# A change to a kernel

A Trainium2 kernel in raw Bass. Each change is traced through the code before it is run; then its result is given, and at the end why.

## The inputs

From the reference program:

~~~python
D_MODEL = 1024
BATCH = 1
SEQ = 512
DEPTH = 2
EPS = 1e-6
ROPE_BASE = 10000.0
MASK_VALUE = -1e30
LOG_FLOOR = 1e-20
HG_HEADS = 4
HG_DK = 128
HG_DV = 128
HG_WIDTH = HG_HEADS * HG_DV
HG_CHUNK = 64
MLA_HEADS = 8
MLA_D_NOPE = 64
MLA_D_ROPE = 32
MLA_D_V = 64
MLA_D_C = 256
MLA_D_CQ = 768
MLA_WIDTH = MLA_HEADS * MLA_D_V
MLA_Q_BLOCK = 128
RET_HEADS = 4
RET_DK = 64
RET_DV = 128
RET_WIDTH = RET_HEADS * RET_DV
RET_CHUNK = 128
IN_SIZES = (
    HG_HEADS * HG_DK, HG_HEADS * HG_DK, HG_WIDTH, HG_WIDTH,
    MLA_D_CQ, MLA_D_C, MLA_D_ROPE, MLA_WIDTH,
    RET_HEADS * RET_DK, RET_HEADS * RET_DK, RET_WIDTH, RET_WIDTH,
    D_MODEL, D_MODEL, D_MODEL,
)
D_IN = sum(IN_SIZES)
kernel_name = "hybrid_hgrn2_mla_retention_block"
_drawn_inputs = setup_inputs
def setup_inputs(seed: int = 0) -> dict:
    key = jax.random.key(seed)
    ks = jax.random.split(key, 20)
    f32 = jnp.float32
    def nrm(k, shape, fan_in):
        return jax.random.normal(k, shape, f32) * (fan_in ** -0.5)
    def gain(k, shape):
        return 1.0 + 0.01 * jax.random.normal(k, shape, f32)
    return {
        "x": jax.random.normal(ks[0], (BATCH, SEQ, D_MODEL), f32),
        "c": jax.random.normal(ks[1], (BATCH, D_MODEL), f32),
        "positions": jnp.broadcast_to(jnp.arange(SEQ, dtype=jnp.int32), (BATCH, SEQ)),
        "norm_g": gain(ks[2], (DEPTH, D_MODEL)),
        "w_mod": 0.5 * nrm(ks[3], (DEPTH, D_MODEL, 3 * D_MODEL), D_MODEL),
        "b_mod": 0.01 * jax.random.normal(ks[4], (DEPTH, 3 * D_MODEL), f32),
        "w_in": nrm(ks[5], (DEPTH, D_MODEL, D_IN), D_MODEL),
        "hg_lb_logits": 0.5 * jax.random.normal(ks[6], (DEPTH, HG_HEADS * HG_DK), f32),
        "hg_onorm_g": gain(ks[7], (DEPTH, HG_DV)),
        "mla_g_cq": gain(ks[8], (DEPTH, MLA_D_CQ)),
        "mla_w_uq": nrm(ks[9], (DEPTH, MLA_D_CQ, MLA_HEADS * (MLA_D_NOPE + MLA_D_ROPE)), MLA_D_CQ),
        "mla_g_ckv": gain(ks[10], (DEPTH, MLA_D_C)),
        "mla_w_ukv": nrm(ks[11], (DEPTH, MLA_D_C, MLA_HEADS * (MLA_D_NOPE + MLA_D_V)), MLA_D_C),
        "w_pa": nrm(ks[12], (DEPTH, HG_WIDTH, D_MODEL), HG_WIDTH),
        "w_pb": nrm(ks[13], (DEPTH, MLA_WIDTH, D_MODEL), MLA_WIDTH),
        "w_pc": nrm(ks[14], (DEPTH, RET_WIDTH, D_MODEL), RET_WIDTH),
        "w_out": nrm(ks[15], (DEPTH, D_MODEL, D_MODEL), D_MODEL),
        "final_g": gain(ks[16], (D_MODEL,)),
    }
def setup_inputs(seed=0):
    import zlib
    import numpy as np
    out = dict(_drawn_inputs(seed))
    spreads = {}
    factors = {'norm_g': 8.0,
     'b_mod': 5.592,
     'hg_lb_logits': 8.0,
     'hg_onorm_g': 8.0,
     'mla_g_cq': 8.0,
     'mla_w_uq': 2.892,
     'mla_g_ckv': 8.0,
     'final_g': 5.726}
    for name, (base, spread) in spreads.items():
        noise = np.random.default_rng([zlib.crc32(name.encode()), seed]).standard_normal(out[name].shape)
        drawn = base * np.exp(spread * noise) if base else spread * noise
        out[name] = __import__('jax').numpy.asarray(drawn.astype(out[name].dtype))
    for name, factor in factors.items():
        out[name] = (out[name] * factor).astype(out[name].dtype)
    return out
~~~

## The kernel

This version passes the check below. Parts that the changes do not touch are left out, as marked.

~~~python
from contextlib import ExitStack
import concourse.bass as bass
import numpy as np
from concourse import mybir
F32 = mybir.dt.float32
F32R = mybir.dt.float32r
BF16 = mybir.dt.bfloat16
I32 = mybir.dt.int32
U32 = mybir.dt.uint32
ACT = mybir.ActivationFunctionType
ALU = mybir.AluOpType
AX = mybir.AxisListType
P = 128
D_MODEL, SEQ, DEPTH = 1024, 512, 2
DT = D_MODEL // P
CH = SEQ // P
HG_HEADS, HG_DK = 4, 128
MLA_HEADS, NOPE, ROPE, MLA_DV, D_C, D_CQ = 8, 64, 32, 64, 256, 768
RET_HEADS, RET_DK, RET_DV = 4, 64, 128
CQT, CKT = D_CQ // P, D_C // P
EPS = 1e-6
MLA_SCALE = float(NOPE + ROPE) ** -0.5
# ... lines 23 to 28 left out
MOD_RING = 6
# ... lines 30 to 42 left out
NORM_TILES = {"cq_norm": range(CQT // 2), "cq_rest": range(CQT // 2, CQT), "ckv_norm": range(CKT)}
MERGES = ("ma", "mb", "mc")
# ... lines 45 to 48 left out
             ("m", 7), ("p", 3)]
    return [(k + b, j) for k, j in order]
def tiles_of(item):
    kind = item[0]
# ... lines 53 to 59 stand in the diff
        return [(CKT, CH * P, 0, CH * P)]
    if kind == "rv":
        return [(DT // CH, CH * P, 0, CH * P)]
    return [(DT, P, 0, P)]
def outs_of(item):
    return CH if item[0] == "mv" else len(tiles_of(item))
# ... lines 66 to 83 left out
def build_schedule(layer):
    s = [("norm",)]
    def item(kind, j):
        s.append(("item", kind, j))
# ... lines 88 to 104 left out
    for it in BATCH + [("cq", 1), ("cq", 2)]:
# ... lines 106 to 108 left out
        for kind, steps in zip(("f", "q", "i", "g"), hg_first(h)):
# ... lines 110 to 117 left out
    s += tail[3] + [("cq_norm",)]
    item("ckv", 1)
    s += [("hg_pv", h - 1), ("cq_rest",)]
    item("kr", 0)
    s += [("hg_rs", h - 1), ("hg_out", h - 1)]
    ma = merge_items("a")
    item(*ma[0])
# ... lines 125 to 137 stand in the diff
        s += [("mla_s", h, 3), ("mla_s", h, 2)]
        if h:
# ... lines 140 to 157 stand in the diff
            s += [("mla_pv", MLA_HEADS - 1), ("mla_rs", MLA_HEADS - 1), ("mla_y", MLA_HEADS - 1)]
        if it == ("rk", 1):
            s.append(("mla_lo", MLA_HEADS - 1))
    mb = merge_items("b")
    for h in range(RET_HEADS):
# ... lines 163 to 168 left out
        if h + 1 < RET_HEADS:
            s.append(("ret_out", h))
# ... lines 171 to 183 left out
ITEM_BASE = np.concatenate([[0], np.cumsum([elements_of(it) * P for it in ITEMS])]).astype(int).tolist()
# ... lines 185 to 188 left out
STREAM = ("st0", "st1")
BANKS = ("st0", "st1", "s0", "s1", "w0", "w1", "o", "misc")
def build_uses(layer):
    count = dict.fromkeys(BANKS, 0)
    uses = {}
    def use(bank, key):
        uses[key] = (bank, count[bank])
        count[bank] += 1
    out = 0
    for s in SCHEDULE[layer]:
        kind = s[0]
        if kind == "norm":
            use("misc", ("ssq",))
        elif kind == "item" and s[1] == "rv":
            if s[2] == 0:
                for t, b in enumerate(RV_BANK):
# ... lines 205 to 210 stand in the diff
                out += 1
        elif kind == "mm" and s[2] < 6:
            use(("s0", "s1")[s[2] % 2], ("lv", s[1], s[2]))
# ... lines 214 to 216 left out
        elif kind in ("hg_pv", "ret_pv"):
            use("o", (kind, s[1]))
        elif kind in ("hg_out", "ret_out", "cq_norm", "ckv_norm"):
            use("misc", s)
        elif kind == "hg_v":
            use("misc", s)
        elif kind == "mla_s":
# ... lines 224 to 233 left out
MOD_W = 512
# ... lines 235 to 237 left out
def add_mod_steps(layer):
# ... lines 239 to 247 left out
    for s in SCHEDULE[layer]:
        out.append(s)
        if s[0] == "item":
            n += 1
            if n <= first:
                continue
            while steps and len(steps) > (total - (n - first)) * (MOD_USED[layer] * (DT + 1)) / total:
                out.append(steps.pop(0))
    assert not steps
    return out
# ... lines 258 to 272 stand in the diff
            group = [s]
            ahead = i + len(BATCH) if layer == 0 and i < len(BATCH) else i + RING - 1
            if i < N_ITEMS and not (layer == 0 and RING - 1 <= i < len(BATCH)):
# ... lines 276 to 278 left out
        else:
            group.append(s)
    assert not later and not first and not split
# ... lines 282 to 301 left out
PAIRS = MLA_HEADS // 2
PER_LAYER = [{
# ... lines 304 to 309 left out
    "rstd_ready": 3 + HG_HEADS + RET_HEADS + MLA_HEADS,
    "gate_sig": GATES, "silu_done": GATES, "sigma_ready": 3 * DT,
    "hz_ln": HG_HEADS, "hz_u": HG_HEADS, "k_built": HG_HEADS, "log_f": HG_HEADS, "b_ready": HG_HEADS,
    "d_ready": 7 * HG_HEADS, "e_ready": 7 * HG_HEADS, "x_built": 7 * HG_HEADS,
    "o_sq_ready": HG_HEADS + RET_HEADS,
# ... lines 315 to 321 stand in the diff
    def __init__(self, layer, per_layer):
        self.layer, self.per_layer = layer, per_layer
        self.asked, self.own = {}, {}
    def bank_of(self, key):
        return USES[self.layer][key][0]
    def at(self, sem, k):
        self.asked[id(sem)] = max(k, self.asked.get(id(sem), 0))
        return sum(self.per_layer[id(sem)][:self.layer]) + k
    def new(self, sem, k):
        return self.asked.get(id(sem), 0) < k
    def use(self, banks, key):
        b, k = USES[self.layer][key]
        return self.at(banks[b], k + 1)
# ... lines 335 to 337 left out
def build(nc, x_t, positions, cst, decay, params_cur, params_nxt, w_stream, w_mod, w_mod_first, out_t):
    ctx = ExitStack()
    with ctx:
# ... lines 341 to 344 left out
        KB = 1024
# ... lines 346 to 362 left out
        t1, t2, y_t = sb("t1", [P, SEQ]), sb("t2", [P, SEQ]), sb("y_t", [P, SEQ])
        sq_sum = sb("sq_sum", [P, SEQ])
# ... lines 365 to 370 left out
        def at(name, offset, shape, dt=F32):
            return nc.alloc_sbuf_tensor_at(name, shape, dt, offset=arena + offset)
# ... lines 373 to 381 left out
        hg_v = at("hg_v", 71 * KB, [P, 2, CH, P])
# ... lines 383 to 387 left out
        mla_q, mla_kv = at("mla_q", 64 * KB, [P, 2, SEQ]), at("mla_kv", 68 * KB, [P, 2, SEQ])
# ... lines 389 to 437 left out
        bank = {n: ctx.enter_context(nc.psum_tensor("ps_" + n, [P, SEQ], F32)) for n in BANKS}
        per_layer = {}
        def signal(name):
            s = sem(name)
            per_layer[id(s)] = [p[name] for p in PER_LAYER]
            return s
        full = {n: signal("full_" + n) for n in BANKS}
        free = {n: signal("free_" + n) for n in BANKS}
        raw_in = [sem(f"raw_in{i}") for i in range(RING)]
        extra_in = [sem(f"extra_in{i}") for i in range(len(EXTRA))]
        mod_in = [signal(f"mod_in{i}") for i in range(2)]
        w_hi_ready = signal("w_hi_ready")
        w_lo_ready = signal("w_lo_ready")
        sq_sum_ready = sem("sq_sum_ready")
        act_link, dve_link = signal("act_link"), signal("dve_link")
        rstd_ready = signal("rstd_ready")
        norm_t, norm_hi, h_ready = signal("norm_t"), signal("norm_hi"), signal("h_ready")
        gate_sig, silu_done, sigma_ready = (signal(n) for n in ("gate_sig", "silu_done", "sigma_ready"))
        hz_ln, hz_u, k_built, log_f = (signal(n) for n in ("hz_ln", "hz_u", "k_built", "log_f"))
# ... lines 457 to 463 stand in the diff
        cur_in, nxt_in, lb_d_ready, lb_e_ready = (signal(n) for n in ("cur_in", "nxt_in", "lb_d_ready", "lb_e_ready"))
        mod_done = signal("mod_done")
        names = ("early_in", "const_in", "pos_in", "par_in", "cond_e", "cond_ready", "pro_link", "pro_mod_done",
# ... lines 467 to 472 left out
        pro_squares = (sq_sum[:], sq_t[:], sq_more[:, 0, :], sq_more[:, 1, :], y_t[:], t1[:], sq_more[:, 2, :], sq_more[:, 3, :])
# ... lines 474 to 481 left out
        def _(sp):
            def load(layer, i):
                n = elements_of(ITEMS[i])
                src = w_stream[layer, ITEM_BASE[i]:ITEM_BASE[i] + P * n].rearrange("(p n) -> p n", p=P)
                if layer == 0 and i in EXTRA:
                    sp.dma_start(raw_extra[:, EXTRA.index(i), 0:n], src).then_inc(extra_in[EXTRA.index(i)], 16)
# ... lines 488 to 492 left out
                sp.dma_start(raw[:, r % RING, 0:n], src).then_inc(raw_in[r % RING], 16)
# ... lines 494 to 508 left out
            for q in range(0, P, ROPE // 2):
                first = P - ROPE // 2 if q % (2 * ROPE) < ROPE else P - ROPE
                sp.dma_start(sin_mla[q:q + ROPE // 2, :], trig[first:first + ROPE // 2, :]).then_inc(tables_in, 16)
            for layer in range(DEPTH):
                for i in range(len(BATCH) if layer == 0 else 0, N_ITEMS):
                    load(layer, i)
                    if layer == 0 and i == len(BATCH) + RING:
                        sp.wait_ge(tables_in, TABLES_IN)
                        for q in (0, ROPE, 3 * ROPE):
                            sp.dma_start(trig[q:q + ROPE, :], trig[2 * ROPE:3 * ROPE, :]).then_inc(tables_mla, 16)
# ... lines 519 to 540 left out
        def _(pe):
            pe.wait_ge(early_in, 16)
            for layer in range(DEPTH):
# ... lines 544 to 552 left out
                def moving(kind, t, k):
                    if kind == "pa":
                        if e.new(y_ready, k + 1):
                            pe.wait_ge(y_ready, e.at(y_ready, k + 1))
                        return y_hi[:, k, :], y_lo[:, k, :]
                    if kind == "pb":
                        if e.new(y_ready, CH + k + 1):
                            pe.wait_ge(y_ready, e.at(y_ready, CH + k + 1))
                        return y_hi[:, k, :], y_lo[:, k, :]
                    if kind == "pc":
# ... lines 563 to 569 stand in the diff
                    if kind in ("mq", "mv"):
                        if e.new(cqn_ready, CQT + k + 1):
                            pe.wait_ge(cqn_ready, e.at(cqn_ready, CQT + k + 1))
                        return ckv_hi[:, k, :], ckv_lo[:, k, :]
# ... lines 574 to 592 left out
                def first_items():
                    behind = 3
# ... lines 595 to 614 left out
                def first_batch():
# ... lines 616 to 627 left out
                    for step in batch_order():
                        if step is not None:
                            first_step(*step)
                        elif j + 1 < DT:
                            j += 1
                            mod_columns(j)
# ... lines 634 to 644 stand in the diff
                            a = first + k * step
                            wh, wl = w_h[:, a:a + m], w_l[:, a:a + m]
                            nc.tensor.matmul(dst[0:m, :], wh, hi, start=(k == 0), stop=False)
                            nc.tensor.matmul(dst[0:m, :], wh, lo, start=False, stop=False)
                            last = nc.tensor.matmul(dst[0:m, :], wl, hi, start=False, stop=(k == nk - 1))
                        done(last, (it, t))
# ... lines 651 to 664 left out
                def retention_values(j):
# ... lines 666 to 679 left out
                    if j < CH - 1:
                        last.then_inc(rv_read, 1)
# ... lines 682 to 695 left out
                for s in SCHEDULE[layer]:
# ... lines 697 to 699 left out
                    elif kind == "norm":
                        pe.wait_ge(sq_sum_ready, layer)
                        column_sums(("ssq",), sq_sum[:])
                    elif kind == "item" and layer == 0 and s[1:] in BATCH:
                        continue
                    elif kind == "item":
                        if ITEM_AT[s[1:]] == 0:
                            first_items()
                        elif kind == "item" and s[1] == "mv":
                            values_item(s[1:])
# ... lines 710 to 716 stand in the diff
                    elif kind == "mm" and s[2] < 6:
                        h, n = s[1:]
                        pe.wait_ge(x_built, e.at(x_built, 7 * h + n + 1))
                        dst = take(("lv", h, n))
                        left, right = (hg_x[:, n % 2, :], hg_x[:, n % 2, :]) if n < 5 else (hg_x[:, 0, :], hg_x[:, 1, :])
                        for k in range(CH):
                            r = slice(k * P, (k + 1) * P)
# ... lines 724 to 739 left out
                    elif kind == "hg_pv":
                        h = s[1]
                        pe.wait_ge(free[e.bank_of(("hg_v", h))], e.use(free, ("hg_v", h)))
# ... lines 743 to 746 left out
                        weighted_values(s, lambda k: hg_v[:, h % 2, k, :], hg_at[h % 2])
                    elif kind in ("hg_out", "ret_out"):
                        pe.wait_ge(o_sq_ready, e.at(o_sq_ready, (0 if kind == "hg_out" else HG_HEADS) + s[1] + 1))
                        column_sums(s, (t2 if kind == "hg_out" else o_sq)[:])
                    elif kind in ("cq_norm", "ckv_norm"):
                        pe.wait_ge(cq_sum, e.at(cq_sum, CQT if kind == "cq_norm" else CQT + CKT))
                        column_sums(s, (sq_sum if kind == "cq_norm" else ckv_sum)[:])
                    elif kind == "mla_s":
# ... lines 755 to 764 stand in the diff
                        dst = take(s)
                        w = (qi + 1) * P
                        nc.tensor.matmul(dst[:, 0:w], mla_q[:, h % 2, qi * P:w], mla_kv[:, h % 2, 0:w],
                                         start=True, stop=False)
                        done(nc.tensor.matmul(dst[:, qi * P:w], ident_bf[:], neg_bf[:], start=False, stop=True), s)
                    elif kind == "mla_t":
                        h, qi = s[1:]
                        pe.wait_ge(free[e.bank_of(("mla_s", h, qi))], e.use(free, ("mla_s", h, qi)))
# ... lines 773 to 776 left out
                    elif kind == "mla_pv":
                        h = s[1]
                        pe.wait_ge(free[e.bank_of(("mla_t", h, 0))], e.use(free, ("mla_t", h, 0)))
                        pe.wait_ge(free[e.bank_of(("mla_t", h, 1))], e.use(free, ("mla_t", h, 1)))
                        pe.wait_ge(free[e.bank_of((("mv", 0), CH - 1))], e.use(free, (("mv", 0), CH - 1)))
                        weighted_values(s, lambda k: values_and_ones(h, k), mla_pt)
                    elif kind == "ret_s":
                        h, k = s[1:]
                        if e.new(ret_qk_ready, 4):
                            pe.wait_ge(ret_qk_ready, e.at(ret_qk_ready, 4))
# ... lines 787 to 804 left out
            nc.tensor.matmul(bank["misc"][:], ones, sq_sum[:], start=True, stop=True).then_inc(fin_sum, 1)
        @block.scalar
        def _(act):
# ... lines 808 to 812 left out
            A(cond_t[:], c("c"), ACT.Exp, scale=-1.0).then_inc(cond_e, 1)
# ... lines 814 to 818 left out
            for layer in range(DEPTH):
                e = Counter(layer, per_layer)
                gated = []
                def split(i):
# ... lines 823 to 828 left out
                    else:
                        r = RING_AT[layer, i]
                        act.wait_ge(raw_in[r % RING], 16 * (r // RING + 1))
                        if r >= RING and RING_ITEMS[r - RING][0] == layer:
                            it = ITEMS[RING_ITEMS[r - RING][1]]
                            if it[0] == "rv" and it[1] < CH - 1:
                                act.wait_ge(rv_read, e.at(rv_read, it[1] + 1))
# ... lines 836 to 838 left out
                    A(hi[:, 0:n], whole[:, 0:n], ACT.Copy).then_inc(w_hi_ready, 1)
                def rsqrt_of(key, width):
                    act.wait_ge(full[e.bank_of(key)], e.use(full, key))
                    src = bank[e.bank_of(key)]
                    A(rstd[:], src[:], ACT.Ln, scale=1.0 / width, bias=eps).then_inc(free[e.bank_of(key)], 1)
                    act.wait_ge(free[e.bank_of(key)], e.use(free, key))
                    A(rstd[:], rstd[:], ACT.Exp, scale=-0.5).then_inc(rstd_ready, 1)
                def gate(it):
# ... lines 847 to 855 left out
                    A(t_n, x_n, ACT.Exp, scale=-1.0).then_inc(act_link, 1)
# ... lines 857 to 859 left out
                    if it[0] in MERGES:
# ... lines 861 to 867 left out
                        A((sigma if mixer else sigma_a)[:, j % 3, :], t_n, ACT.Exp, scale=-1.0).then_inc(sigma_ready, 1)
                    else:
                        A(t_n, t_n, ACT.Exp, scale=-1.0).then_inc(gate_sig, 1)
                def copy_out(key, dst, src=None):
                    act.wait_ge(full[e.bank_of(key)], e.use(full, key))
                    src = bank[e.bank_of(key)] if src is None else src
                    A(dst, src[:], ACT.Copy).then_inc(free[e.bank_of(key)], 1)
                def item(it):
# ... lines 876 to 880 left out
                    if kind == "f":
                        act.wait_ge(free[e.bank_of((it, 0))], e.use(free, (it, 0)))
                        A(hz_b[:], hz_a[:], ACT.Exp, scale=-1.0).then_inc(act_link, 1)
# ... lines 884 to 886 left out
                        A(hz_c[:], hz_b[:], ACT.Exp, scale=-1.0).then_inc(act_link, 1)
                        act.wait_ge(act_link, e.made(act_link))
                        A(hz_c[:], hz_c[:], ACT.Ln, scale=one_lb[:, j:j + 1], bias=lb[:, j:j + 1]).then_inc(log_f, 1)
# ... lines 890 to 892 left out
                    elif kind in ("cq", "ckv"):
                        n = j if kind == "cq" else CQT + j
                        act.wait_ge(full[e.bank_of((it, 0))], e.use(full, (it, 0)))
                        src = bank[e.bank_of((it, 0))]
                        if n >= 1:
                            act.wait_ge(cq_sum, e.at(cq_sum, n))
                        A(sq_t[:], src[:], ACT.Square).then_inc(cq_sq, 1)
                        copy_out((it, 0), cq_raw[:, j, :] if kind == "cq" else ckv_raw[:, j, :], src)
                    elif kind == "kr":
                        act.wait_ge(full[e.bank_of((it, 0))], e.use(full, (it, 0)))
# ... lines 903 to 918 stand in the diff
                        copy_out((it, 0), sq_sum[:])
                    elif kind == "mv":
                        for t in range(CH):
                            copy_out((it, t), values_of(t), bank[e.bank_of((it, t))][:].rearrange("p (a b m) -> p a b m", a=PAIRS, b=2))
# ... lines 923 to 928 left out
                    elif kind == "pc":
                        for m in (2 * j, 2 * j + 1):
                            act.wait_ge(mg_t, e.at(mg_t, m + 1))
                            A(mg_hi[:, m, :], merged[:, m, :], ACT.Copy).then_inc(mg_hi_ready, 1)
# ... lines 933 to 943 left out
                for s in MIXERS_FIRST[layer]:
# ... lines 945 to 970 left out
                    elif kind == "hz" and s[2] == 1:
                        h = s[1]
                        act.wait_ge(hz_u, e.at(hz_u, h + 1))
                        A(hz_a[:], hz_a[:], ACT.Exp, scale=-1.0).then_inc(act_link, 1)
                        act.wait_ge(act_link, e.made(act_link))
                        A(hg_k[:, h % 2, :], hz_a[:], ACT.Copy, scale=one_lb[:, h:h + 1]).then_inc(k_built, 1)
# ... lines 977 to 980 left out
                    elif kind == "ex":
# ... lines 982 to 985 left out
                        elif n == 5:
                            act.wait_ge(x_built, e.at(x_built, 7 * h + 5))
                            A(hg_e[:, 0, :], hg_e[:, 1, :], ACT.Exp, scale=-1.0).then_inc(act_link, 1)
# ... lines 989 to 995 left out
                    elif kind == "hg_cross":
# ... lines 997 to 1000 left out
                        src = bank[e.bank_of(("cross0", h))]
# ... lines 1002 to 1004 left out
                        src = bank[e.bank_of(("cross1", h))]
                        copy_out(("cross1", h), hg_at[h % 2][:, 1, 2 * P:], src[:, 0:2 * P])
                    elif kind in ("hg_pv", "ret_pv"):
                        act.wait_ge(full[e.bank_of(s)], e.use(full, s))
                        src = bank[e.bank_of(s)]
                        A((t2 if kind == "hg_pv" else o_sq)[:], src[:], ACT.Square).then_inc(o_sq_ready, 1)
                    elif kind == "hg_rs":
                        rsqrt_of(("hg_out", s[1]), HG_DK)
                    elif kind in ("hg_out", "ret_out"):
# ... lines 1014 to 1017 left out
                        A((y_hi if kind == "hg_out" else yc_hi)[:, s[1], :], y_t[:], ACT.Copy).then_inc(y_hi_ready, 1)
                    elif kind in NORM_TILES:
# ... lines 1020 to 1022 left out
                        for j in NORM_TILES[kind]:
                            act.wait_ge(cqn_t, e.at(cqn_t, n0 + j + 1))
                            A(his[:, j, :], raws[:, j, :], ACT.Copy).then_inc(cqn_hi, 1)
                    elif kind == "mla_s":
# ... lines 1027 to 1031 left out
                        act.wait_ge(p_max, e.at(p_max, n + 1))
                        src = bank[e.bank_of(s)]
                        w = (qi + 1) * P
                        A(mla_p[:, qi % 2, 0:w], src[:, 0:w], ACT.Exp, bias=neg_max[:, qi:qi + 1]).then_inc(free[e.bank_of(s)], 1)
                    elif kind == "mla_t" and s[2] % 2 == 0:
                        h, qi = s[1:]
                        act.wait_ge(full[e.bank_of(s)], e.use(full, s))
                        src = bank[e.bank_of(s)]
# ... lines 1040 to 1043 left out
                    elif kind == "mla_rs":
                        h = s[1]
                        key = ("mla_pv", h)
                        own, other = (slice(0, MLA_DV), slice(MLA_DV, P))[::1 if h % 2 == 0 else -1]
                        act.wait_ge(full[e.bank_of(key)], e.use(full, key))
                        src = bank[e.bank_of(key)]
                        A(rstd[own, :], src[other, :], ACT.Ln).then_inc(act_link, 1)
                        act.wait_ge(act_link, e.made(act_link))
                        A(rstd[own, :], rstd[own, :], ACT.Exp, scale=-1.0).then_inc(rstd_ready, 1)
                    elif kind == "mla_y" and s[1] % 2 == 1:
                        pair = s[1] // 2
                        if pair == 0:
                            act.wait_ge(full[e.bank_of((("pa", DT // 2 - 1), 1))], e.use(full, (("pa", DT // 2 - 1), 1)))
                        act.wait_ge(y_t_ready, e.at(y_t_ready, CH + pair + 1))
                        A(y_hi[:, pair, :], y_t[:], ACT.Copy).then_inc(y_hi_ready, 1)
# ... lines 1059 to 1066 left out
            A(rstd[:], bank["misc"][:], ACT.Ln, scale=1.0 / D_MODEL, bias=eps).then_inc(fin_link, 1)
            act.wait_ge(fin_link, 1)
            A(rstd[:], rstd[:], ACT.Exp, scale=-0.5).then_inc(fin_rstd, 1)
        @block.vector
        def _(dve):
# ... lines 1072 to 1077 left out
            for layer in range(DEPTH):
# ... lines 1079 to 1084 left out
                def ret_rope(key, dst):
                    dve.wait_ge(full[e.bank_of(key)], e.use(full, key))
                    ps = bank[e.bank_of(key)]
# ... lines 1088 to 1096 left out
                    V.tensor_tensor(dst, t1[:], t2[:], ALU.add).then_inc(ret_qk_ready, 1)
                    dve.wait_ge(ret_qk_ready, e.made(ret_qk_ready))
                def mla_rope(t, blocks):
                    if 0 in blocks:
                        V.tensor_tensor(t1[:], t[:], trig[:], ALU.mult)
                    for n in blocks:
                        a = slice(n * ROPE, (n + 1) * ROPE)
                        b = slice((n ^ 1) * ROPE, ((n ^ 1) + 1) * ROPE)
                        last = V.tensor_tensor(t2[a, :], t[b, :], sin_mla[b, :], ALU.mult)
                    return last
# ... lines 1107 to 1120 left out
                def silu(it, dst, factor=1.0):
                    waiting.append((bounded(it), dst, factor))
# ... lines 1123 to 1129 left out
                def item(it):
# ... lines 1131 to 1156 left out
                    elif kind in ("pa", "pb", "pc"):
                        mixer = "abc".index(kind[1])
                        for t in range(2):
                            m = 2 * j + t
                            dve.wait_ge(full[e.bank_of((it, t))], e.use(full, (it, t)))
                            ps = bank[e.bank_of((it, t))]
                            dve.wait_ge(sigma_ready, e.at(sigma_ready, mixer * DT + m + 1))
                            dst = merged[:, m, :] if mixer == 0 else t1[:]
                            V.tensor_tensor(dst, ps[:], (sigma if mixer else sigma_a)[:, m % 3, :], ALU.mult).then_inc(free[e.bank_of((it, t))], 1)
                            dve.wait_ge(free[e.bank_of((it, t))], e.use(free, (it, t)))
                            if mixer == 1:
                                V.tensor_tensor(merged[:, m, :], merged[:, m, :], t1[:], ALU.add).then_inc(dve_link, 1)
                                dve.wait_ge(dve_link, e.made(dve_link))
                            elif mixer == 2:
                                V.tensor_tensor(merged[:, m, :], merged[:, m, :], t1[:], ALU.add).then_inc(mg_t, 1)
                                dve.wait_ge(mg_t, e.made(mg_t))
                        if mixer == 2:
# ... lines 1174 to 1186 stand in the diff
                        ret_rope((it, 0), (ret_q if kind == "rq" else ret_k)[:, j, :])
                    elif kind == "wo":
                        dve.wait_ge(full[e.bank_of((it, 0))], e.use(full, (it, 0)))
                        ps = bank[e.bank_of((it, 0))]
                        V.scalar_tensor_tensor(x[:, j, :], ps[:], gate[:, j:j + 1], x[:, j, :], ALU.mult, ALU.add).then_inc(free[e.bank_of((it, 0))], 1)
# ... lines 1192 to 1214 left out
                def level_exponents(h, n):
# ... lines 1216 to 1227 left out
                    elif n == 5:
                        bv = b.rearrange("p (c m) -> p c m", m=BASE)
                        V.tensor_tensor(centre[:], bv[:, :, 1], bv[:, :, 2], ALU.add).then_inc(dve_link, 1)
                        dve.wait_ge(dve_link, e.made(dve_link))
# ... lines 1232 to 1238 left out
                def level_operands(h, n):
# ... lines 1240 to 1263 left out
                    else:
                        def v(t):
                            return t.rearrange("p (c m) -> p c m", m=P)
                        V.tensor_tensor(hg_qc[:, :, 0:P], v(q[:, P:]), v(hg_e6[:, 1, :]), ALU.mult).then_inc(dve_link, 1)
                        dve.wait_ge(dve_link, e.made(dve_link))
                        V.tensor_scalar(hg_qc[:, 1, P:2 * P], hg_qc[:, 2, 0:P], g_last[:, 2:3], None, ALU.mult).then_inc(dve_link, 1)
                        dve.wait_ge(dve_link, e.made(dve_link))
                        V.tensor_scalar(hg_qc[:, 0, P:3 * P], hg_qc[:, 1, 0:2 * P], g_last[:, 1:2], None, ALU.mult).then_inc(dve_link, 1)
                        dve.wait_ge(dve_link, e.made(dve_link))
                        V.tensor_tensor(hg_kd[:], hg_e6[:, 0, :], k[:, 0:3 * P], ALU.mult).then_inc(x_built, 1)
                def level_select(h, n):
                    dve.wait_ge(full[e.bank_of(("lv", h, n))], e.use(full, ("lv", h, n)))
                    ps = bank[e.bank_of(("lv", h, n))]
# ... lines 1277 to 1282 left out
                    if n < 5:
# ... lines 1284 to 1287 left out
                        src = ps[:, 0:SEQ // 2].rearrange("p (c b m) -> p c b m", b=b, m=m)
# ... lines 1289 to 1300 left out
                def lower_bounds():
                    dve.wait_ge(cur_in, e.at(cur_in, 16))
                    lg = pc("logits").rearrange("p (l h) -> p l h", h=HG_HEADS)
                    V.tensor_tensor(lb_t[:], lg[:, 0, :], lg[:, 1, :], ALU.max).then_inc(dve_link, 1)
                    dve.wait_ge(dve_link, e.made(dve_link))
                    for i in range(2, DEPTH):
                        V.tensor_tensor(lb_t[:], lb_t[:], lg[:, i, :], ALU.max).then_inc(dve_link, 1)
                        dve.wait_ge(dve_link, e.made(dve_link))
# ... lines 1309 to 1311 left out
                    V.tensor_tensor(lb_t[:], lb_e[:, 0, :], lb_e[:, 1, :], ALU.add).then_inc(dve_link, 1)
                    dve.wait_ge(dve_link, e.made(dve_link))
                    for i in range(2, DEPTH):
                        V.tensor_tensor(lb_t[:], lb_t[:], lb_e[:, i, :], ALU.add).then_inc(dve_link, 1)
# ... lines 1316 to 1339 left out
                def mod_terms(j, first, last):
                    acc = bank["o"][:, (j % 2) * 2 * P:(j % 2 + 1) * 2 * P]
                    for k in range(first, last):
                        src, by = pro_w[:, j % MOD_RING, k, :], cond[:, k:k + 1]
# ... lines 1344 to 1391 left out
                for s in MIXERS_FIRST[layer]:
# ... lines 1393 to 1420 left out
                    elif kind in ("hg_out", "ret_out"):
# ... lines 1422 to 1424 left out
                        ps = bank["o"]
# ... lines 1426 to 1431 left out
                        V.tensor_tensor(y_t[:], y_t[:], hg_g[:, h % 2, :] if kind == "hg_out" else ret_g[:], ALU.mult).then_inc(y_t_ready, 1)
# ... lines 1433 to 1451 left out
                    elif kind == "kr_rope":
# ... lines 1453 to 1460 left out
                        mla_rope(k_rope, (2, 3)).then_inc(dve_link, 1)
                        dve.wait_ge(dve_link, e.made(dve_link))
                        V.tensor_tensor(mla_kv[0:NOPE, 1, :], t1[0:NOPE, :], t2[0:NOPE, :], ALU.add)
                        V.tensor_tensor(mla_kv[NOPE:P, 0, :], t1[NOPE:P, :], t2[NOPE:P, :], ALU.add).then_inc(k_ready, 1)
                        dve.wait_ge(k_ready, e.made(k_ready))
                    elif kind == "mla_s":
                        h, qi = s[1:]
                        dve.wait_ge(full[e.bank_of(s)], e.use(full, s))
                        ps = bank[e.bank_of(s)]
                        V.reduce_max(neg_max[:, qi:qi + 1], ps[:, 0:(qi + 1) * P], axis=AX.X, negate=True).then_inc(p_max, 1)
                        dve.wait_ge(p_max, e.made(p_max))
                    elif kind == "mla_t" and s[2] % 2 == 1:
                        h, qi = s[1:]
                        dve.wait_ge(full[e.bank_of(s)], e.use(full, s))
                        ps = bank[e.bank_of(s)]
                        if h >= 1:
                            dve.wait_ge(full[e.bank_of(("mla_pv", h - 1))], e.use(full, ("mla_pv", h - 1)))
                        V.tensor_copy(mla_pt[:, 0:qi + 1, qi * P:(qi + 1) * P],
                                      ps[:, 0:(qi + 1) * P].rearrange("p (a b) -> p a b", b=P)).then_inc(free[e.bank_of(s)], 1)
                        dve.wait_ge(free[e.bank_of(s)], e.use(free, s))
# ... lines 1481 to 1492 stand in the diff
                    elif kind == "mla_y":
                        h = s[1]
                        key = ("mla_pv", h)
                        own = slice(0, MLA_DV) if h % 2 == 0 else slice(MLA_DV, P)
                        next_rstd()
                        V.tensor_tensor(y_t[own, :], bank["o"][own, :], rstd[own, :], ALU.mult).then_inc(free[e.bank_of(key)], 1)
                        dve.wait_ge(free[e.bank_of(key)], e.use(free, key))
                        if h % 2 == 1:
                            V.tensor_tensor(y_t[:], y_t[:], mla_g[:, (h // 2) % 2, :], ALU.mult).then_inc(y_t_ready, 1)
                            dve.wait_ge(y_t_ready, e.made(y_t_ready))
                    elif kind == "ret_s":
                        h, k = s[1:]
                        dve.wait_ge(full[e.bank_of(s)], e.use(full, s))
                        ps = bank[e.bank_of(s)]
# ... lines 1507 to 1510 left out
                        V.tensor_tensor(ret_sc[:, k, k * P:], ps[:, 0:SEQ - k * P], ret_decay[:, h, 0:SEQ - k * P],
# ... lines 1512 to 1526 left out
                    elif kind == "mod_sum":
# ... lines 1528 to 1532 left out
                        ps = bank[e.bank_of(s)][:, 0:MOD_W // P]
                        dst, bias = ((gate, pc("b_gate")), (shift, pn("b_shift")), (scale_g, pn("b_scale")))[what]
                        V.tensor_tensor(dst[:, r], ps, bias[:, r], ALU.add).then_inc(free[e.bank_of(s)], 1)
                        dve.wait_ge(free[e.bank_of(s)], e.use(free, s))
                        if what == 2:
                            V.scalar_tensor_tensor(dst[:, r], dst[:, r], 1.0, pn("norm_g")[:, r], ALU.add, ALU.mult).then_inc(dve_link, 1)
                            dve.wait_ge(dve_link, e.made(dve_link))
# ... lines 1540 to 1575 left out
    kind, j = item
# ... lines 1577 to 1581 left out
    at = {"q": "a_q", "f": "a_f", "i": "a_i", "g": "a_g", "cq": "b_cq", "ckv": "b_ckv", "bg": "b_g", "rq": "c_q", "rk": "c_k",
          "cg": "c_g", "ma": "m_a", "mb": "m_b", "mc": "m_c"}
    if kind in at:
# ... lines 1585 to 1602 left out
    if kind in ("pa", "pb", "pc"):
# ... lines 1604 to 1649 left out
~~~

## The check

Each version is built for the chip and then run in the instruction-level simulator with its race detector on. The run must end, and the outputs must be finite and agree with the reference within bounds. A version can fail by a data race, a semaphore race, a deadlock, NaN or inf, wrong values, a read of memory that it has not written, or a refusal by the build. The simulator fills memory that was never written with NaN and refuses most reads of bytes that still belong to an earlier tile. The race detector takes semaphore waits and drains, with what follows from them, as order. Queue order serves between TensorE's matmuls and transposes, except in the row-tile case below; on another engine it does not order a compute instruction's write after an earlier compute instruction's read, whatever the distance. It also counts as data races, when nothing orders them, two engines on one PSUM bank and 32-partition quadrant, reads included; two matmuls from different row tiles of one tiling mode into one bank and quadrant; and two Pool instructions in which different Q7 cores both read or both write the same 16 partitions, the cores being counted from each operand's start partition. A wait on an engine's compute instruction covers its earlier compute instructions. Most reads of SBUF or PSUM bytes last written under another tensor's name are refused, padding included.

## Change 1, to the kernel above

~~~diff
--- before.py
+++ after.py
@@ -53,7 +53,7 @@
     if kind in ("pa", "pb", "pc"):
         return [(4, P, 0, 2 * P), (4, P, P, 2 * P)]
     if kind == "mq":
-        return [(CQT, P, 0, P), (CKT, P, CQT * P, P)]
+        return [(CKT, P, CQT * P, P), (CQT, P, 0, P)]
     if kind == "mr":
         return [(CQT, P, 0, P)]
     if kind == "mv":
@@ -125,13 +125,12 @@
     s.append(("ckv_norm",))
     for n, it in enumerate(ma[1:-4]):
         item(*it)
-        if n < 2:
-            s.append(("kr_rope", n))
-    for it, other, t in zip(ma[-4:], (("mr", 0), ("mv", 0), ("mq", 0)), (("mr_rope", 0), None, ("mq_odd", 0))):
+        if n in (1, 3):
+            s.append(("kr_rope", n // 2))
+    for it, others in zip(ma[-4:], ([("mr", 0), ("mr_rope", 0, 0)], [("mr_rope", 0, 1), ("mv", 0)], [("mk", 0), ("mq_odd", 0), ("mq", 0)])):
         item(*it)
-        item(*other)
-        if t:
-            s.append(t)
+        for t in others:
+            s.append(("item",) + t if t[0] in ("mr", "mv", "mq") else t)
     item(*ma[-1])
     behind = [("bg", 1), ("mq", 1), ("mr", 1), ("mq", 2), ("bg", 2), ("mq", 3), ("bg", 3), ("rq", 0)]
     for h in range(MLA_HEADS):
@@ -140,18 +139,22 @@
             s.append(("mla_pv", h - 1))
         else:
             item("bg", 0)
-        if h % 2 == 1 and h > 1:
-            s.append(("mla_lo", h - 2))
         if h == 3:
-            s.append(("mr_rope", 1))
+            s.append(("mr_rope", 1, 0))
+        if behind[h][0] == "mq":
+            s.append(("mk", behind[h][1]))
         s += [("mla_t", h, 3), ("mla_t", h, 2)]
         if h:
             s += [("mla_rs", h - 1), ("mla_y", h - 1)]
         s += [("mla_s", h, 1), ("mla_s", h, 0)]
+        if h == 3:
+            s.append(("mr_rope", 1, 1))
+        if behind[h][0] == "mq":
+            s.append(("mq_odd", behind[h][1]))
+        if h % 2 == 1 and h > 1:
+            s.append(("mla_lo", h - 2))
         item(*behind[h])
         s += [("mla_t", h, 1), ("mla_t", h, 0)]
-        if behind[h][0] == "mq":
-            s.append(("mq_odd", behind[h][1]))
     for it in [("rq", 1), ("rk", 0), ("rk", 1)] + [("rv", j) for j in range(CH)]:
         item(*it)
         if it == ("rq", 1):
@@ -205,6 +208,9 @@
                     use(b, ("rv", t))
         elif kind == "item" and layer == 0 and s[1:] in BATCH:
             use(BATCH_BANK[BATCH.index(s[1:])], (s[1:], 0))
+        elif kind == "mk" or kind == "item" and s[1] == "mq":
+            use(STREAM[out % 2], (("mq", s[-1]), 0 if kind == "mk" else 1))
+            out += 1
         elif kind == "item":
             for t in range(outs_of(s[1:])):
                 use(STREAM[out % 2], (s[1:], t))
@@ -258,15 +264,19 @@
 SCHEDULE = [add_mod_steps(layer) for layer in range(DEPTH)]
 USES, BANK_USES = zip(*[build_uses(layer) for layer in range(DEPTH)])
 EARLY = ("hz", "sel", "xb", "ex", "mod_acc")
-LATER = ("hg_v", "hg_out", "mla_y", "ret_out")
+LATER = ("hg_v", "hg_out", "mla_y", "ret_out", "cq_norm", "cq_rest", "ckv_norm")
 NEXT = ("hg_rs",)
 def mixers_first(layer):
     out, group, later, first, split, i = [], [], [], [], [], -1
     for s in SCHEDULE[layer] + [("item",)]:
         if s[0] == "item":
             out += first + split + [t for t in group if t[0] in EARLY]
-            out += later + [t for t in group if t[0] == "item"]
-            out += [t for t in group if t[0] not in EARLY + LATER + NEXT + ("item",)]
+            others = [t for t in group if t[0] not in EARLY + LATER + NEXT + ("item",)]
+            n = 0
+            if group and group[0][1:2] == ("bg",):
+                n = 1 + max(k for k, t in enumerate(others) if t[0] in ("mla_s", "mla_t") and t[2] == 2 and k < 6)
+                assert others[n - 1][0] == ("mla_s" if group[0][2] else "mla_t")
+            out += later + others[:n] + [t for t in group if t[0] == "item"] + others[n:]
             later = [t for t in group if t[0] in LATER]
             first = [t for t in group if t[0] in NEXT]
             i += 1
@@ -315,7 +325,7 @@
     "y_t_ready": HG_HEADS + PAIRS + RET_HEADS, "y_hi_ready": HG_HEADS + PAIRS + RET_HEADS,
     "y_ready": HG_HEADS + PAIRS + RET_HEADS,
     "cq_sq": CQT + CKT, "cq_sum": CQT + CKT, "cqn_t": CQT + CKT, "cqn_hi": CQT + CKT, "cqn_ready": CQT + CKT,
-    "q_ready": PAIRS, "k_ready": 1, "k_even": PAIRS, "p_max": CH * MLA_HEADS, "ret_qk_ready": 4, "rv_read": CH - 1,
+    "q_ready": PAIRS, "q_even": PAIRS, "k_ready": 1, "k_even": PAIRS, "p_max": CH * MLA_HEADS, "ret_qk_ready": 4, "rv_read": CH - 1,
     "act_link": LINKS["act"], "dve_link": LINKS["dve"] - (MOD_SECTIONS - MOD_USED[layer]) // 2,
 } for layer in range(DEPTH)]
 class Counter:
@@ -457,7 +467,7 @@
         b_ready, d_ready, e_ready, x_built = (signal(n) for n in ("b_ready", "d_ready", "e_ready", "x_built"))
         o_sq_ready, y_t_ready, y_hi_ready, y_ready = (signal(n) for n in ("o_sq_ready", "y_t_ready", "y_hi_ready", "y_ready"))
         cq_sq, cq_sum, cqn_t, cqn_hi, cqn_ready = (signal(n) for n in ("cq_sq", "cq_sum", "cqn_t", "cqn_hi", "cqn_ready"))
-        q_ready, k_ready, k_even, p_max = (signal(n) for n in ("q_ready", "k_ready", "k_even", "p_max"))
+        q_ready, q_even, k_ready, k_even, p_max = (signal(n) for n in ("q_ready", "q_even", "k_ready", "k_even", "p_max"))
         ret_qk_ready, decay_in, rv_read = signal("ret_qk_ready"), signal("decay_in"), signal("rv_read")
         mg_t, mg_hi_ready, mg_ready = (signal(n) for n in ("mg_t", "mg_hi_ready", "mg_ready"))
         x_sq, x_sum = signal("x_sq"), signal("x_sum")
@@ -563,7 +573,7 @@
                         if e.new(y_ready, 2 * CH + k + 1):
                             pe.wait_ge(y_ready, e.at(y_ready, 2 * CH + k + 1))
                         return yc_hi[:, k, :], yc_lo[:, k, :]
-                    if kind in ("mq", "mr") and t == 0:
+                    if (kind, t) in (("mq", 1), ("mr", 0)):
                         if e.new(cqn_ready, k + 1):
                             pe.wait_ge(cqn_ready, e.at(cqn_ready, k + 1))
                         return cq_hi[:, k, :], cq_lo[:, k, :]
@@ -634,11 +644,13 @@
                             if j < 4:
                                 fill(FILL[3])
                     pe.wait_ge(const_in, 16)
-                def item(it):
+                def item(it, some=None):
                     i = ITEM_AT[it]
                     pe.wait_ge(w_lo_ready, e.at(w_lo_ready, i + 1))
                     _, w_h, w_l = weights(layer, i)
                     for t, (nk, m, first, step) in enumerate(tiles_of(it)):
+                        if some is not None and t != some:
+                            continue
                         dst = take((it, t))
                         for k in range(nk):
                             hi, lo = moving(it[0], t, k)
@@ -710,7 +722,9 @@
                         elif s[1] == "rv":
                             retention_values(s[2])
                         elif ITEM_AT[s[1:]] > 1:
-                            item(s[1:])
+                            item(s[1:], 1 if s[1] == "mq" else None)
+                    elif kind == "mk":
+                        item(("mq", s[1]), 0)
                     elif kind == "hg_v":
                         pe.wait_ge(free[e.bank_of((("i", s[1]), 0))], e.use(free, (("i", s[1]), 0)))
                         transposes(s, lambda k: hg_vt[:, k * P:(k + 1) * P])
@@ -755,10 +769,11 @@
                         h, qi = s[1:]
                         pair = ("mq", h // 2)
                         if qi == CH - 1 and h % 2 == 0:
-                            pe.wait_ge(free[e.bank_of((pair, 0))], e.use(free, (pair, 0)))
+                            pe.wait_ge(q_even, e.at(q_even, h // 2 + 1))
                             pe.wait_ge(q_ready, e.at(q_ready, h // 2 + 1))
                             pe.wait_ge(k_even, e.at(k_even, h // 2 + 1))
                         elif qi == CH - 1:
+                            pe.wait_ge(free[e.bank_of((pair, 0))], e.use(free, (pair, 0)))
                             pe.wait_ge(free[e.bank_of((pair, 1))], e.use(free, (pair, 1)))
                         if e.new(k_ready, 1):
                             pe.wait_ge(k_ready, e.at(k_ready, 1))
@@ -903,16 +918,16 @@
                         src = bank[e.bank_of((it, 0))]
                         copy_out((it, 0), k_rope[:], src)
                     elif kind == "mq":
-                        act.wait_ge(full[e.bank_of((it, 0))], e.use(full, (it, 0)))
-                        src = bank[e.bank_of((it, 0))]
+                        act.wait_ge(full[e.bank_of((it, 1))], e.use(full, (it, 1)))
+                        src = bank[e.bank_of((it, 1))]
                         if j >= 1:
                             act.wait_ge(full[e.bank_of(("mla_s", 2 * j - 2, 0))], e.use(full, ("mla_s", 2 * j - 2, 0)))
                             act.wait_ge(full[e.bank_of(("mla_s", 2 * j - 2, 1))], e.use(full, ("mla_s", 2 * j - 2, 1)))
-                        A(mla_q[0:NOPE, 0, :], src[0:NOPE, :], ACT.Copy, scale=MLA_SCALE)
+                        A(mla_q[0:NOPE, 0, :], src[0:NOPE, :], ACT.Copy, scale=MLA_SCALE).then_inc(q_even, 1)
                         if j >= 1:
                             act.wait_ge(full[e.bank_of(("mla_s", 2 * j - 1, 0))], e.use(full, ("mla_s", 2 * j - 1, 0)))
                             act.wait_ge(full[e.bank_of(("mla_s", 2 * j - 1, 1))], e.use(full, ("mla_s", 2 * j - 1, 1)))
-                        A(mla_q[NOPE:P, 1, :], src[NOPE:P, :], ACT.Copy, scale=MLA_SCALE).then_inc(free[e.bank_of((it, 0))], 1)
+                        A(mla_q[NOPE:P, 1, :], src[NOPE:P, :], ACT.Copy, scale=MLA_SCALE).then_inc(free[e.bank_of((it, 1))], 1)
                     elif kind == "mr":
                         if j:
                             act.wait_ge(q_ready, e.at(q_ready, 2 * j))
@@ -1174,13 +1189,6 @@
                             for m in (2 * j, 2 * j + 1):
                                 dve.wait_ge(mg_hi_ready, e.at(mg_hi_ready, m + 1))
                                 lo_part(mg_lo[:, m, :], merged[:, m, :], mg_hi[:, m, :], mg_ready)
-                    elif kind == "mq":
-                        r = slice(0, NOPE) if j % 2 == 0 else slice(NOPE, P)
-                        V.tensor_scalar(mla_q[NOPE:P, 0, :], sq_sum[r, :], MLA_SCALE, None, ALU.mult)
-                        V.tensor_scalar(mla_q[0:NOPE, 1, :], sq_sum[r, :], MLA_SCALE, None, ALU.mult).then_inc(q_ready, 1)
-                        dve.wait_ge(full[e.bank_of((it, 1))], e.use(full, (it, 1)))
-                        ps = bank[e.bank_of((it, 1))]
-                        V.tensor_copy(mla_kv[0:NOPE, 0, :], ps[0:NOPE, :]).then_inc(k_even, 1)
                     elif kind in ("rq", "rk"):
                         if layer == 0:
                             dve.wait_ge(tables_in, TABLES_IN)
@@ -1481,12 +1489,22 @@
                     elif kind == "mr_rope":
                         key = (("mr", s[1]), 0)
                         dve.wait_ge(free[e.bank_of(key)], e.use(free, key))
-                        mla_rope(sq_sum, range(P // ROPE)).then_inc(dve_link, 1)
+                        if s[2] == 0:
+                            mla_rope(sq_sum, (0, 1))
+                            continue
+                        mla_rope(sq_sum, (2, 3)).then_inc(dve_link, 1)
                         dve.wait_ge(dve_link, e.made(dve_link))
                         V.tensor_tensor(sq_sum[:], t1[:], t2[:], ALU.add).then_inc(dve_link, 1)
                         dve.wait_ge(dve_link, e.made(dve_link))
+                    elif kind == "mk":
+                        key = (("mq", s[1]), 0)
+                        dve.wait_ge(full[e.bank_of(key)], e.use(full, key))
+                        V.tensor_copy(mla_kv[0:NOPE, 0, :], bank[e.bank_of(key)][0:NOPE, :]).then_inc(k_even, 1)
                     elif kind == "mq_odd":
-                        key = (("mq", s[1]), 1)
+                        key = (("mq", s[1]), 0)
+                        r = slice(0, NOPE) if s[1] % 2 == 0 else slice(NOPE, P)
+                        V.tensor_scalar(mla_q[NOPE:P, 0, :], sq_sum[r, :], MLA_SCALE, None, ALU.mult)
+                        V.tensor_scalar(mla_q[0:NOPE, 1, :], sq_sum[r, :], MLA_SCALE, None, ALU.mult).then_inc(q_ready, 1)
                         V.tensor_copy(mla_kv[NOPE:P, 1, :], bank[e.bank_of(key)][NOPE:P, :]).then_inc(free[e.bank_of(key)], 1)
                     elif kind == "mla_lo":
                         y_out(CH + s[1] // 2, y_hi[:, s[1] // 2, :], y_lo[:, s[1] // 2, :])
~~~

### Trace

1. The hunks, in order.
- `tiles_of("mq")`: the two tiles swap. Tile 0 is now the ckv tile (offset CQT*P), tile 1 the cq tile.
- Schedule: kr_rope moves to n = 1 and 3; mr_rope splits in two; `mk` is new; `mq_odd` moves before its mq item; `mla_lo` moves later.
- `build_uses`: mk takes a STREAM bank for tile 0, the mq item takes the next for tile 1.
- `mixers_first`: cq_norm, cq_rest and ckv_norm join LATER; bg items are consumed after `others[:n]`.
- New semaphore `q_even`, count PAIRS.
- PE: `moving`, `item(it, some)`, mk, and the waits of mla_s.
- ACT: mq reads tile 1. DVE: the mq branch disappears; mk and mq_odd take its work.

2. Does the tile swap keep each weight with its operand? Weight columns come from `a = first + k * step`. Tile 0 starts at 6*128 = 768 with 2 steps, tile 1 at 0 with 6. In `moving`, ("mq",1) and ("mr",0) take cq; ("mq",0) falls through to `kind in ("mq", "mv")`, which takes ckv. The pairs agree. The definition of elements_of is left out, so whether it is sensitive to tile order is not shown.

3. Banks and counts. For `("item","mq",j)`, `s[-1]` is j, as for `("mk",j)`, so the keys are ((mq,j),1) and ((mq,j),0). No other item stands between mk and its mq, so they take opposite STREAM banks. Streaming from h=0 runs bg0, bg1, mk1, mq1, mr1, mk2, mq2, bg2, mk3, mq3, bg3. Then mk1 reuses bg0's bank, mk2 reuses mq1's (freed by ACT), bg2 reuses mk2's (freed by mq_odd 2), and mk3 reuses mq2's. Each releasing instruction depends only on earlier PE work. Tile 0 is freed once, by mq_odd, and tile 1 once, by ACT's second copy.

4. Who makes the mla_s operands ready? For even h, `mla_q[0:NOPE,0]` comes from ACT with `.then_inc(q_even, 1)`, and `mla_q[NOPE:P,0]` from mq_odd before its q_ready increment. `mla_kv[0:NOPE,0]` comes from mk with k_even, and the rope rows from k_ready. PE waits for all four, at h//2+1 for the paired ones. For odd h, `mla_q[NOPE:P,1]` is covered by free of (pair,1), `mla_q[0:NOPE,1]` by the earlier q_ready, and `mla_kv[NOPE:P,1]` by free of (pair,0). No half lacks a wait. Each of the three per-pair signals gets four increments per layer, matching PAIRS.

5. Can mk or mq_odd overwrite operands PE still reads? Take j=1, h=1. The DVE order of the bg1 group is t(0,1), t(0,0), s(1,3), s(1,2), bg1, pv0, mk1, t(1,3), t(1,2), rs0, s(1,1), s(1,0), mq_odd1. mk1 writes slot 0 of mla_kv, read only by h=0; DVE has waited for full of mla_s(0,0), the last of those. mq_odd1 writes mla_q slots 0 and 1 and mla_kv slot 1, read by h=0 and h=1; DVE has waited for full of mla_s(1,0). Full is incremented by the mask matmul, the last of its group, so earlier matmuls are covered. For j=2 (h=3) and j=3 (h=5) the same order holds. ACT's two copies keep their explicit waits on mla_s(2j-2, 0 and 1) and mla_s(2j-1, 0 and 1).

6. PSUM sharing: mk's bank is read by DVE alone, in mk and in mq_odd, and mq's bank by ACT alone. PE retakes mk's bank on free, incremented by the later DVE read; a wait on an engine's compute instruction covers its earlier compute instructions. The collision of two engines on one bank and quadrant, about which the Trainium skill's PSUM page warns, is closed by those free waits.

7. The split mr_rope. Part 0 does t1 over all rows and t2 blocks 0 and 1 without an increment; part 1 does blocks 2 and 3 and increments dve_link, and the wait on it covers part 0 before `t1 + t2` is read. Does anything clobber t1 or t2 between? For mr 0 one ma-group item intervenes; pa has `dst = merged[:, m, :] if mixer == 0`, so t1 is not used. For mr 1 the parts lie in one group, between them mk, mla_t and mla_s, which use neither. The dve_link total is unchanged. In `t2[a], t[b], sin_mla[b]` both inputs start at the same partition, so the start-quadrant hang on the VectorE page of the Trainium skill does not apply. Temporaries in the left-out silu code are not visible.

8. sq_sum lifetime. mq_odd 0 and 1 read mr 0's result, rows 0–63 and 64–127. ACT's copy for mr 1 waits for q_ready 2, reached at mq_odd 1 in h=1, before mr 1 in h=2. mr_rope(1,0) waits for its free, and mr_rope(1,1) precedes mq_odd 2. For the first pair, mr_rope(0,1) precedes mq_odd 0.

9. kr_rope: the slice `ma[1:-4]` must reach n=3. The merge list shown ends with m 7 and p 3, implying 12 items, so n runs 0 to 6 and both parts are issued, before the mla_s at h=0. The items between do not use t1 with mixer 0.

10. The bg asserts. For bg0 the others are t(0,3), t(0,2), s(0,1), s(0,0): n=2 and others[1] is mla_t, as j=0 requires. For bg1, index 3 is s(1,2), while t(1,2) stands at 7, beyond k<6: n=4, mla_s. For bg3, without mk, t(7,2) stands at 6, also excluded. One inserted mod_sum shifts these by one harmlessly.

11. Does consuming bg late stall? PE issues bg1, then t(0,1) to s(1,2), which use banks other than STREAM. ACT and DVE share the order, so neither waits for the other's bg work before s(1,2). mla_y(1) needs bg0's gate, issued well earlier.

12. LATER additions. cq_norm is emitted before item ckv 1, cq_rest before item kr, hg_rs(3) at the start of ma 0's group, then hg_out(3), and ckv_norm before ma 1. ACT's waits on cqn_t for every tile protect rstd before hg_rs(3) rewrites it. Cqn tiles stay in order, so mr asks up to 6 and mk and mv up to 8 later. Misc uses keep PE's order.

13. mla_lo(h-2): mla_y(h-2) is emitted at the start of the group holding it, and mla_y(h-1), which rewrites y_t, in the next. The order y, lo, next y survives. Before mk, PE waits for the mq item's `w_lo_ready`; its split is scheduled through `i + RING - 1`, two items ahead, and PE's last tile is still tile 1 for reuse.

14. Weighing: no fault stands in the printed lines. The riskiest access is mq_odd's write of mla_q and mla_kv beside PE's reads, closed by DVE's `dve.wait_ge(full[e.bank_of(s)], e.use(full, s))` for mla_s(2j-1,0). What remains is hidden temporaries and packing helpers. The forecast is a pass.

Verdict before the run: it passes the check (chance of passing: 83 in 100).

### Result

The version failed with a data race.

~~~text
RaceCondition: Single-core race (core 0)
WRITE(y_t) without proper synchronization with prior op READ(y_t) which is DVE instruction #962, but this WRITE is only synchronized with DVE instructions through #958.
Prior Instruction I-13272 : DVE TensorTensor wait:S[y_hi_ready]>=18 out=[dt.float32r@y_lo_93_set+512:[[2048, 128], [1, 512]]] in=[dt.float32@y_t_set:[[512, 128], [1, 512]], dt.float32@y_hi_92_set+512:[[2048, 128], [1, 512]]] op=AluOpType.subtract  update:S[y_ready]++1
Current Instruction I-13274 : DVE TensorTensor wait:S[rstd_ready]>=31 out=[dt.float32@y_t_set:[[512, 64], [1, 512]]] in=[dt.float32@ps_o_set:[[512, 64], [1, 512]], dt.float32@rstd_set:[[512, 64], [1, 512]]] op=AluOpType.mult  update:S[free_o]++1
~~~

## Trying a fix

The prior read, #962, subtracts `y_hi` from `y_t` into `y_lo` at +512: `mla_lo` of head 3, layer 1. The write is `mla_y` of head 4. The moved `s.append(("mla_lo", h - 2))` puts this step after `mla_s(5, 0)` and `mq_odd` 3, last in the `bg` 2 group. `mixers_first` defers `mla_y(4)` to the start of the next group. DVE's last own wait is for `p_max` of `mla_s(5, 0)`, #958. `mq_odd` adds #959 to #961 and waits for none. Formerly `mla_t` waits followed `mla_lo`. Queue order does not order this write after the read. The repair can supply a DVE wait on the read's own `y_ready` increment. In the `mla_lo` branch it also covers heads 1 and 5, whose placement is the same, and leaves the new schedule alone.

~~~diff
--- before.py
+++ after.py
@@ -1509,4 +1509,5 @@
                     elif kind == "mla_lo":
                         y_out(CH + s[1] // 2, y_hi[:, s[1] // 2, :], y_lo[:, s[1] // 2, :])
+                        dve.wait_ge(y_ready, e.at(y_ready, CH + s[1] // 2 + 1))
                     elif kind == "mla_y":
                         h = s[1]
~~~

`y_ready` gets four increments from the HGRN2 heads and then one per pair, so `CH + s[1] // 2 + 1` is the one just issued; PE uses the same count. DVE cannot deadlock on it, and `mla_y` then comes after the read. No increment total changes. The risk left is a fault later in layer 1, likely where modulation steps no longer supply waits between groups; most other paths have already run in layer 0. Chance of passing: 87 in 100.

The patched version passed the check.

The pass confirms that the missing order on `y_t` was the fault and that the wait added no deadlock; the patched version was not run on a chip. The wait cures it, heads 1 and 5 included, though no run tested those alone. DVE gives up the overlap of each low part with what follows, head 7's too. A wait in `mla_y` before an even head's write is another place. That modulation steps supply waits was a guess.

## Why change 1 failed

The rule is the check's: off TensorE, queue order does not order a compute instruction's write after an earlier compute instruction's read. Before the change, the copy of `mla_t(h, 3)` and its `dve.wait_ge(free[e.bank_of(s)], e.use(free, s))` stood between; a wait on that later DVE instruction covered the read. No run here shows whether a chip would be harmed: the Trainium skill's VectorE page measures stale same-engine reads after writes, while this is a write after a read.

The trace in hindsight. Step 13 went wrong: "The order y, lo, next y survives." It named the very pair of steps that failed, then took their issue order on DVE for completion order, without asking for a wait between the subtract and the next write of `y_t`.

Two printed things point to it, though the bodies of `y_out` and `next_rstd` are left out. The `mla_y` branch calls only `next_rstd()` before `V.tensor_tensor(y_t[own, :], ...`. In the old schedule the moved `mla_lo` was followed by `mla_t` and `mla_s` branches, whose DVE self-waits on `free` and `p_max` came before `mla_y`; in the new one those stand ahead of `mla_lo`. Listing DVE's order around the moved step, as step 5 did for mk and mq_odd, would have shown no covering wait left in the printed lines.

Why the message names pair 1 of layer 1 and no earlier pair is not shown. Step 14's "no fault stands in the printed lines" falls with step 13. Step 5's order for the mk and mq_odd writes holds.

To carry over. When a schedule change moves a step that reads a shared SBUF buffer, list the same-engine steps between it and the next write of that buffer, before and after. Check that a wait or a drain covering the read still lies between, because a self-wait of a bystander step may have been the only order.
